# A change to a kernel

A Trainium2 kernel in Tile. Each change is traced through the code before it is run; then its result is given, and at the end why.

## The inputs

From the reference program:

~~~python
D_MODEL = 1024
BATCH = 1
SEQ = 256
DEPTH = 2
N_EVEN = (DEPTH + 1) // 2
N_ODD = DEPTH // 2
EPS = 1e-6
LRU_WIDTH = D_MODEL // 2
LRU_BLOCKS = 8
LRU_BLOCK = LRU_WIDTH // LRU_BLOCKS
CONV_W = 4
LRU_C = 8.0
FOX_HEADS = 8
FOX_HEAD_DIM = (D_MODEL // 2) // FOX_HEADS
FOX_WIDTH = FOX_HEADS * FOX_HEAD_DIM
Q_BLOCK = 128
EVEN_SPLITS = [LRU_WIDTH, 2 * LRU_WIDTH, 2 * LRU_WIDTH + FOX_WIDTH, 2 * LRU_WIDTH + 2 * FOX_WIDTH, 2 * LRU_WIDTH + 3 * FOX_WIDTH]
EVEN_IN = 2 * LRU_WIDTH + 3 * FOX_WIDTH + FOX_HEADS
GLA_HEADS = 4
GLA_DK = (D_MODEL // 2) // GLA_HEADS
GLA_DV = D_MODEL // GLA_HEADS
GLA_RANK = 16
GLA_TAU = 16.0
GLA_CHUNK = 64
GLA_KW = GLA_HEADS * GLA_DK
GLA_VW = GLA_HEADS * GLA_DV
ODD_SPLITS = [GLA_KW, 2 * GLA_KW, 2 * GLA_KW + GLA_VW, 2 * GLA_KW + 2 * GLA_VW]
ODD_IN = 2 * GLA_KW + 2 * GLA_VW + GLA_RANK
D_FF = 2816
N_EXPERTS = 8
TOP_K = 2
D_FF_EXPERT = 3584
kernel_name = "hybrid_rglru_fox_gla_moe"
~~~

The reference program's inputs, by name, type and shape:

~~~text
x: float32 [1, 256, 1024]
norm_mix: float32 [2, 1024]
norm_ffn: float32 [2, 1024]
norm_final: float32 [1024]
ev_w_in: float32 [1, 1024, 2568]
ev_conv_w: float32 [1, 4, 512]
ev_conv_b: float32 [1, 512]
ev_ga_w: float32 [1, 8, 64, 64]
ev_ga_b: float32 [1, 512]
ev_gx_w: float32 [1, 8, 64, 64]
ev_gx_b: float32 [1, 512]
ev_lambda: float32 [1, 512]
ev_f_b: float32 [1, 8]
ev_w_out: float32 [1, 1024, 1024]
ev_ffn_w1: float32 [1, 1024, 2816]
ev_ffn_w3: float32 [1, 1024, 2816]
ev_ffn_w2: float32 [1, 2816, 1024]
od_w_in: float32 [1, 1024, 3088]
od_gate_w2: float32 [1, 16, 512]
od_gate_b: float32 [1, 512]
od_head_norm: float32 [1, 1024]
od_w_out: float32 [1, 1024, 1024]
od_router: float32 [1, 1024, 8]
od_exp_w1: float32 [1, 8, 1024, 3584]
od_exp_w3: float32 [1, 8, 1024, 3584]
od_exp_w2: float32 [1, 8, 3584, 1024]
~~~

## The kernel

This version passes the check below. Parts that the changes do not touch are left out, as marked.

~~~python
from contextlib import ExitStack, contextmanager
import concourse.bass as bass
import concourse.tile as tile
from concourse import mybir
F32 = mybir.dt.float32
F32R = mybir.dt.float32r
BF16 = mybir.dt.bfloat16
U32 = mybir.dt.uint32
I32 = mybir.dt.int32
AF = mybir.ActivationFunctionType
ALU = mybir.AluOpType
AX = mybir.AxisListType
P = 128
T = 256
NB = T // P
D = 1024
KD = D // P
# ... lines 18 to 23 left out
E8 = 8
FE = 3584
NC_E = FE // 512
RAW = 3
# ... lines 28 to 31 left out
RAW_ORDER = "raw", "x1", "x2", "raw", "x0", "x3", "raw"
TOK_SUBS = 2
# ... lines 34 to 41 left out
def _build(ctx, tc, nc, a, out, dump, stop):
    V, S, G, PE, SP = nc.vector, nc.scalar, nc.gpsimd, nc.tensor, nc.sync
# ... lines 44 to 46 left out
    const = ctx.enter_context(pool("const"))
    sm = ctx.enter_context(pool("sm", 4))
    psT = ctx.enter_context(pool("psT", 2, space=PSUM))
    wraw = [ctx.enter_context(pool("wraw", RAW, "right"))]
# ... lines 51 to 73 left out
    def load(src, name, cuts=1, between=None):
        tag = "raw"
        if len(wraw) > 1:
            tag = RAW_ORDER[loads[0] % len(RAW_ORDER)]
            loads[0] += 1
        t = wraw[tag != "raw"].tile([P, 4096], F32, tag=tag, name=name)
        n = src.shape[-1] // cuts
        for i in range(cuts):
            d = SP.dma_start(t[:, i * n:(i + 1) * n], src[:, i * n:(i + 1) * n])
            if len(wraw) > 1:
                tc.keep_in_program_order(d)
            if between:
                between(i)
        return t
    def loose(ins):
        return ins
    def half_steps(raw, name, n=2, cuts=1):
        r, steps = [], []
        for i in range(n):
# ... lines 93 to 96 left out
            part = raw[:, i * 2048:(i + 1) * 2048]
            m = 2048 // cuts
            for c in range(cuts):
                c = slice(c * m, c * m + m)
                steps.append((h[:, c], l[:, c], part[:, c]))
            r.append((h, l))
        return r, steps
    def halves(raw, name, n=2, cuts=1, each=loose):
        r, steps = half_steps(raw, name, n, cuts)
        for step in steps:
            split(*step, each)
        return r
    def split(dh, dl, src, each=loose, copy=S.copy):
        h = each(copy(dh, src))
        each(V.tensor_sub(dl, src, dh.bitcast(F32)))
        return h
    def mm3(ps, st, mv, first, last, each=None):
        for i, (x, y) in enumerate(((0, 0), (0, 1), (1, 0))):
            m = PE.matmul(ps, st[x], mv[y], start=first and i == 0, stop=last and i == 2)
            if each:
                each(m)
    S.preload_act_table_set("natural_log_exp_and_others")
    res = const.tile([P, NB, D], F32, name="res")
    cm = const.tile([P, CM_N], F32, name="cm")
    pc = const.tile([P, PC_N], F32, name="pc")
    gnp = ctx.enter_context(pool("gnp"))
    def gain(i, q=S):
        g = gnp.tile([P, D], F32, tag="gn", name=f"gn{i}")
        q.dma_start(g, a["gn"][i:i + 1, :].to_broadcast([P, D]))
        return g
    g0 = gnp.tile([1, D], F32, tag="gn", name="gn0")
    SP.dma_start(g0, a["gn"][0:1, :])
    SP.dma_start(res[:, 0, :], a["x"][0:P, :])
    SP.dma_start(cm, a["cm"])
# ... lines 131 to 139 stand in the diff
        v = sm.tile([P, n], F32, tag="rv", name=f"{name}v")
        each(V.tensor_scalar(v, ss, scale, EPS, op0=ALU.mult, op1=ALU.add))
        if r is None:
            r = sm.tile([P, n], F32, tag="rs", name=f"{name}r")
        G.tensor_tensor(r, v, mh[:, 0:1].to_broadcast([P, n]), op=ALU.pow)
        return r
    nrm = ctx.enter_context(pool("nrm"))
    def norm_stat(x, name, each=loose):
        xn = nrm.tile([P, D], F32, tag="xn", name=f"{name}n")
        ss = sm.tile([P, 1], F32, tag="ss", name=f"{name}s")
        each(S.activation(xn, x, AF.Square, accum_out=ss))
        return xn, rstd_of(ss, 1, name, 1.0 / D, None, each)
    def norm_half(xn, x, r, g, half, each=loose):
        c = slice(half * 512, half * 512 + 512)
        each(V.scalar_tensor_tensor(xn[:, c], x[:, c], r, g[half], op0=ALU.mult, op1=ALU.mult))
    def norm(x, g, name):
        xn, r = norm_stat(x, name)
        V.scalar_tensor_tensor(xn, x, r, g, op0=ALU.mult, op1=ALU.mult)
        return xn
    def to_T(xn, dst, b, name, js=range(KD // 4), each=loose):
        for j in js:
            ps = pt_(f"{name}t{j}")
            for q in range(4):
                k = 4 * j + q
                each(PE.transpose(ps[:, q * P:(q + 1) * P], xn[:, k * P:(k + 1) * P], ident))
            v = ps.rearrange("p (q t) -> p q t", q=4)
            split(dst[0][:, 4 * j:4 * j + 4, b * P:(b + 1) * P], dst[1][:, 4 * j:4 * j + 4, b * P:(b + 1) * P], v, each)
# ... lines 167 to 169 left out
    def proj_S(ws, xT, evac, name, mid=None, each=None):
        for hf in range(2):
            H, L = ws[hf]
            H = H.rearrange("p (k c) -> p k c", k=KD)
            L = L.rearrange("p (k c) -> p k c", k=KD)
            ps = pj(f"{name}{hf}")
            for t in range(2):
                o = ps[:, t * T:(t + 1) * T]
                for k in range(KD):
                    c = slice(t * P, (t + 1) * P)
                    mm3(o, (H[:, k, c], L[:, k, c]), (xT[0][:, k, :], xT[1][:, k, :]), k == 0, k == KD - 1, each)
                if mid and hf and not t:
                    mid()
            evac(hf, ps.rearrange("p (t n) -> p t n", t=2))
    def proj_M(ws, xT, evac, name):
        for b in range(NB):
            c = slice(b * P, (b + 1) * P)
            for i, w in enumerate(ws):
                ps = pj(f"{name}{b}{i}")
                for k in range(KD):
                    H, L = (t.rearrange("p (k c) -> p k c", c=512)[:, k % 4, :] for t in w[k // 4])
                    mm3(ps, (xT[0][:, k, c], xT[1][:, k, c]), (H, L), k == 0, k == KD - 1)
                evac(b, i, ps)
    def proj_K(w, yT, k0, name):
        for b in range(NB):
            c = slice(b * P, (b + 1) * P)
            for half in range(2):
                ps = pj(f"{name}{b}{half}")
                for k in range(4):
                    H, L = (t.rearrange("p (k c) -> p k c", c=D)[:, k % 2, half * 512:half * 512 + 512] for t in w[k // 2])
                    mm3(ps, (yT[0][:, k0 + k, c], yT[1][:, k0 + k, c]), (H, L), k == 0, k == 3)
                resid(b, half, ps)
    def resid(b, half, ps):
        c = slice(half * 512, half * 512 + 512)
        return V.tensor_add(res[:, b, c], res[:, b, c], ps)
    def log1p_exp_neg_abs(o, z, e, u, each=loose):
        each(S.activation(e, z, AF.Abs))
        each(S.activation(e, e, AF.Exp, scale=-1.0))
        V.tensor_scalar(u, e, 1.0, None, op0=ALU.add)
        V.scalar_tensor_tensor(e, u, 1.0, e, op0=ALU.subtract, op1=ALU.subtract)
        each(S.activation(o, u, AF.Ln))
        each(S.activation(u, o, AF.Exp, scale=-1.0))
# ... lines 212 to 215 left out
    with banks(a=2, b=2, c=2):
        with pool("st") as st:
# ... lines 218 to 221 left out
            def warm(n, name):
                ps = pt_(name)
                for _ in range(n):
                    tc.keep_in_program_order(PE.matmul(ps, idle[:, :P], idle, start=True, stop=True))
            warm(WARM[0], "warm0")
            gains = [pa(f"pg{half}") for half in range(2)]
            for half in range(2):
                tc.keep_in_program_order(
                    PE.matmul(gains[half], ones, g0[:, half * 512:half * 512 + 512], start=True, stop=True))
            warm(WARM[1], "warm1")
        pin = tc.keep_in_program_order
        w, steps = half_steps(wv, "wv", cuts=2)
        for b in range(NB):
            x = res[:, b, :]
            xn, r = norm_stat(x, f"n0{b}", pin)
            if b:
                split(*steps[2], pin)
            for half in range(2):
                norm_half(xn, x, r, gains, half, pin)
            if not b:
                split(*steps[0], pin)
            to_T(xn, xT, b, f"n0{b}", each=pin)
            split(*steps[1 + 2 * b], pin)
        dump("xTh", xT[0]); dump("xTl", xT[1])
        with pool("ev") as ev:
# ... lines 247 to 261 left out
            V.tensor_scalar(sp[:, 1, :], lam, -1.0, 0.0, op0=ALU.mult, op1=ALU.max)
            V.tensor_add(sp[:, 2, :], sp[:, 0, :], sp[:, 1, :])
            V.tensor_scalar(sp[:, 3, :], sp[:, 2, :], 4.0, None, op0=ALU.mult)
            sp4 = sp[:, 3, :]
            psf = pb("psf")
            for k in range(KD):
                mm3(psf[:NR, :T], tuple(t[:, k].rearrange("p q c -> p (q c)") for t in wfs), (xT[0][:, k, :], xT[1][:, k, :]),
# ... lines 269 to 272 left out
            V.tensor_scalar(fz, psf[:NR, :T], pc[:NR, PC_FB:PC_FB + 1], None, op0=ALU.add)
# ... lines 274 to 276 left out
            V.tensor_tensor_scan(cs, ft, fl, 0.0, op0=ALU.mult, op1=ALU.add)
# ... lines 278 to 280 left out
            for q in (3, 4):
                V.scalar_tensor_tensor(cs, part, pc[:NR, PC_FM + q:PC_FM + q + 1], cs, op0=ALU.mult, op1=ALU.add)
# ... lines 283 to 285 left out
            V.tensor_scalar(ci, part, pc[:NR, PC_FM:PC_FM + 1], pc[:NR, PC_FM + 1:PC_FM + 2], op0=ALU.mult, op1=ALU.add)
            V.tensor_scalar(cj, part, pc[:NR, PC_FM + 2:PC_FM + 3], pc[:NR, PC_FM:PC_FM + 1], op0=ALU.mult, op1=ALU.add)
            rb = ev.tile([NR, H8, T], BF16, name="rb")
            for h in range(H8):
                V.tensor_scalar(rb[:, h, :], cj, cm[:NR, CM_DEL + h:CM_DEL + h + 1], None, op0=ALU.mult)
            gw = ev.tile([P, 2, 4, P], F32, tag="gw", name="gw")
            v = ev.tile([P, NB, 512], F32, name="v")
            proj_M([w], xT, lambda b, i, ps: S.copy(v[:, b, :], ps), "pv")
            identb = ev.tile([P, P], BF16, name="identb")
            tc.keep_in_program_order(V.tensor_copy(identb, ident))
            causb = ev.tile([P, P], BF16, name="causb")
            tc.keep_in_program_order(V.tensor_copy(causb, caus))
# ... lines 298 to 300 left out
            proj_S(wxr, xT, lambda hf, ps: S.copy(xr[:, 2 * hf:2 * hf + 2, 3:], ps), "pxr")
            def conv():
                xc = t4("xc")
                for t in range(4):
                    wj = lambda j: pc[:, PC_CONVW + 4 * t + j:PC_CONVW + 4 * t + j + 1]
                    V.tensor_scalar(xc[:, t, :], xr[:, t, 0:T], wj(0), pc[:, PC_CONVB + t:PC_CONVB + t + 1],
                                    op0=ALU.mult, op1=ALU.add)
                    for j in range(1, 4):
                        V.scalar_tensor_tensor(xc[:, t, :], xr[:, t, j:j + T], wj(j), xc[:, t, :],
                                               op0=ALU.mult, op1=ALU.add)
# ... lines 311 to 318 left out
            def put_y(hf, ps):
                pin(S.activation(yr[:, 2 * hf:2 * hf + 2, :], ps, AF.Gelu_apprx_tanh))
                if not hf:
                    split(*k_steps[0], pin)
            proj_S(wyr, xT, put_y, "pyr")
            rg, ig, qv = t4("rg"), t4("ig"), t4("qv")
            for t in range(4):
                ps = (pb, pt_)[t // 2](f"gg{t}")
                for q in range(2):
                    pin(PE.matmul(ps[:, q * T:(q + 1) * T], gw[:, q, t, :], xc[:, t, :], start=True, stop=True))
# ... lines 329 to 332 left out
            split(*k_steps[1], pin, V.tensor_copy)
# ... lines 334 to 342 left out
            def put_q(hf, ps):
                if not hf:
                    pin(S.activation(xc, rg, AF.Ln, bias=1.0))
                    pin(S.activation(xc, xc, AF.Exp, scale=-1.0))
                    for step in o_steps[:2]:
                        split(*step, pin, V.tensor_copy)
                for s in range(2):
                    r = slice(64 * s, 64 * s + 64)
                    pin(S.mul(qz[r, 2 * hf:2 * hf + 2, s, :], ps[r], 0.125))
            proj_S(wq, xT, put_q, "pq")
            pin(V.scalar_tensor_tensor(qv, rg, 1.0, xc, op0=ALU.add, op1=ALU.mult))
            pin(V.scalar_tensor_tensor(qv, qv, 2.0, xc, op0=ALU.subtract, op1=ALU.mult))
            pin(V.tensor_mul(ig, ig, qv))
            pin(V.scalar_tensor_tensor(ig, st, -2.0, ig, op0=ALU.mult, op1=ALU.mult))
            pin(V.scalar_tensor_tensor(rg, rg, 1.0, qv, op0=ALU.subtract, op1=ALU.mult))
            hl = qv
            for t in range(4):
                pin(V.tensor_tensor_scan(hl[:, t, :], rg[:, t, :], ig[:, t, :], 0.0, op0=ALU.mult, op1=ALU.add))
# ... lines 361 to 363 left out
            def scores(b, hp):
                n = P * (b + 1)
                pl = pa(f"pl{b}{hp}")
                for s in range(2):
                    o = pl[:, s * n:(s + 1) * n]
                    pin(PE.matmul(o, qz[:, hp, s, b * P:(b + 1) * P], kT[:, hp, 0:n], start=True, stop=False))
                    pin(PE.matmul(o, ci[:, b * P:(b + 1) * P], rb[:, 2 * hp + s, 0:n], start=False, stop=False))
                    pin(PE.matmul(o[:, n - P:n], identb, causb, start=False, stop=True))
# ... lines 372 to 381 left out
            def weights(p, sme, n):
                pin(V.reciprocal(sme, sme))
                for s in range(2):
                    pin(V.tensor_scalar(p[:, s * n:(s + 1) * n], p[:, s * n:(s + 1) * n], sme[:, s:s + 1], None, op0=ALU.mult))
                return p
            def turned(b, hp, p):
                n = 2 * P * (b + 1)
                pt = pt_(f"pt{b}{hp}")
                for i in range(2 * (b + 1)):
                    pin(PE.transpose(pt[:, i * P:(i + 1) * P], p[:, i * P:(i + 1) * P], ident))
                pT = ev.tile([P, 512], F32, tag="pT", name=f"pT{b}{hp}", bufs=2)
                pin(S.copy(pT[:, :n], pt[:, :n]))
                return pT
            def values(b, hp, pT):
                n = P * (b + 1)
                pv = pb(f"pv{b}{hp}")
                for s in range(2):
                    vc = slice((2 * hp + s) * 64, (2 * hp + s) * 64 + 64)
                    for j in range(b + 1):
                        pin(PE.matmul(pv[64 * s:64 * s + 64, 0:P], v[:, j, vc], pT[:, s * n + j * P:s * n + j * P + P],
                                      start=j == 0, stop=j == b))
                c = slice(b * P, b * P + P)
                return yb[0][:, hp, c], yb[1][:, hp, c], pv[:, :P]
            def out_part(w, yT, b, half, ps, ks):
                c = slice(b * P, (b + 1) * P)
                for k in ks:
                    H, L = (t.rearrange("p (k c) -> p k c", c=D)[:, k % 2, half * 512:half * 512 + 512] for t in w[k // 2])
                    mm3(ps, (yT[0][:, k, c], yT[1][:, k, c]), (H, L), k == 0, k == 3, pin)
            todo = [(b, hp) for b in range(NB) for hp in range(4)]
# ... lines 411 to 415 left out
            def early():
                for hf in range(2):
                    c = slice(2 * hf, 2 * hf + 2)
                    pin(V.tensor_mul(yr[:, c, :], yr[:, c, :], hl[:, c, :]))
                    pin(S.copy(ya[0][:, c, :], yr[:, c, :]))
                    ahead.append(exps(*scores(*todo[hf])))
                for hf in range(2):
                    c = slice(2 * hf, 2 * hf + 2)
                    pin(V.tensor_sub(ya[1][:, c, :], yr[:, c, :], ya[0][:, c, :].bitcast(F32)))
                for hf in range(2):
                    low(o_steps[2 + hf])
                    ahead[hf] = weights(*ahead[hf])
            def low(step):
                pin(V.tensor_sub(step[1], step[2], step[0].bitcast(F32)))
            def high(step):
                pin(S.copy(step[0], step[2]))
            for step in o_steps[2:]:
                high(step)
            proj_S(wk, xT, lambda hf, ps: pin(S.copy(kT[:, 2 * hf:2 * hf + 2, :], ps)), "pk", early)
# ... lines 435 to 439 left out
            for i, (b, hp) in enumerate(todo):
# ... lines 441 to 447 left out
                if i < 6:
                    p = scores(*todo[i + 2])
                if i == 6:
                    xn, r = norm_stat(res[:, 0, :], "n10", pin)
# ... lines 452 to 460 left out
                if i == 6:
                    pin(V.scalar_tensor_tensor(xn, res[:, 0, :], r, gains1, op0=ALU.mult, op1=ALU.mult))
# ... lines 463 to 477 left out
    with banks(a=2, b=4):
        gains = gains1
        xT = fT
        with pool("fn", 2) as fn:
            acc = {(b, half): pb(f"fy{b}{half}") for b in range(NB) for half in range(2)}
            def down(s, hid, w2, b, halfs=range(2), each=None):
                H, L = (t.rearrange("p (k c) -> p k c", c=D) for t in w2)
# ... lines 485 to 489 left out
            def up_tok(s, w, hid, b, mid=None):
                c = slice(b * P, b * P + P)
                ps = pa(f"pu{s}{b}")
                for hf in range(2):
                    H, L = (t.rearrange("p (k c) -> p k c", k=KD) for t in w[hf])
                    for k in range(KD):
                        mm3(ps[:, hf * T:(hf + 1) * T], (xT[0][:, k, c], xT[1][:, k, c]), (H[:, k, :], L[:, k, :]),
                            k == 0, k == KD - 1, pin)
                    if mid and not hf:
                        mid()
                hs = fn.tile([P, T], F32, tag="ht", name=f"ht{s}{b}")
                pin(S.activation(hs, ps[:, :T], AF.Silu))
                pin(V.tensor_mul(hs, hs, ps[:, T:]))
                def rest():
                    pt = pt_(f"pw{s}{b}")
                    for k in range(2):
                        pin(PE.transpose(pt[:, k * P:(k + 1) * P], hs[:, k * P:(k + 1) * P], ident))
                    split(hid[0][:, :, c], hid[1][:, :, c], pt[:, :T].rearrange("p (k t) -> p k t", k=2), pin)
# ... lines 508 to 511 left out
            def get_w(s, each=loose):
                ws[s] = f130 if s == 0 else halves(load(a["ffn13"][s], f"f13{s}"), f"f13{s}", each=each)
                hids[s] = new_hid(s)
            def get_w2(s):
                n = min(2, NSUB - s)
                for i, w in enumerate(halves(load(a["ffn2"][s // 2][:, :n * 2048], f"f2{s}"), f"f2{s}", n)):
# ... lines 518 to 521 left out
            split(*steps[0], pin)
            xn, r = norm_stat(res[:, 1, :], "n11", pin)
            pin(V.scalar_tensor_tensor(xn, res[:, 1, :], r, gains, op0=ALU.mult, op1=ALU.mult))
            split(*steps[1], pin)
# ... lines 526 to 528 left out
            rests.append(up_tok(1, ws[1], hids[1], 0, lambda: to_T(xn, xT, 1, "n11", each=pin)))
            for s in range(2):
                rests.append(up_tok(s, ws[s], hids[s], 1, turn))
            turn()
            todo = list(range(TOK_SUBS))
            for s in range(TOK_SUBS, NSUB):
                get_w(s)
                hs = fn.tile([P, 2, T], F32, tag="hs", name=f"hs{s}")
                def up(hf, ps, hs=hs, hid=hids[s]):
                    if hf == 0:
                        S.activation(hs, ps, AF.Silu)
                    else:
                        V.tensor_mul(hs, hs, ps)
                        split(hid[0], hid[1], hs)
                proj_S(ws[s], xT, up, f"pf{s}", turn if rests else None)
                while todo and todo[0] < NSUB - LAST_SUBS and (len(todo) > 1 or s > TOK_SUBS):
                    d = todo.pop(0)
# ... lines 546 to 551 left out
                todo.append(s)
            for d in todo:
# ... lines 554 to 560 left out
            for b in range(NB):
                for i, d in enumerate(todo):
                    for half in range(2):
                        down(d, hids[d], w2s[d], b, (half,), pin)
                        if d == todo[-1]:
                            pin(resid(b, half, acc[b, half]))
                    if not b and i == 0:
                        split(*o_steps[0], pin)
                    if b and i == 0:
                        pin(V.scalar_tensor_tensor(xn, res[:, 0, :], r, gains2, op0=ALU.mult, op1=ALU.mult))
                        split(*o_steps[1], pin)
                    if b and i == 1:
                        to_T(xn, oT, 0, "n20", each=pin)
                        pin(S.copy(o_steps[2][0], o_steps[2][2]))
                xn, r = norm_stat(res[:, b, :], f"n2{b}", pin)
# ... lines 576 to 580 left out
    pin = tc.keep_in_program_order
    xT = oT
    def high(step):
        pin(S.copy(step[0], step[2]))
    def low(step):
        pin(V.tensor_sub(step[1], step[2], step[0].bitcast(F32)))
    def mov(w, b, ps, ks=range(KD)):
        c = slice(b * P, (b + 1) * P)
        for k in ks:
            H, L = (t.rearrange("p (k c) -> p k c", c=512)[:, k % 4, :] for t in w[k // 4])
            mm3(ps, (xT[0][:, k, c], xT[1][:, k, c]), (H, L), k == 0, k == KD - 1, pin)
    with pool("od") as od:
# ... lines 593 to 602 left out
        pin(S.dma_start(wr, a["odr"]))
# ... lines 604 to 617 left out
        def value(b, i, ps):
            return pin(S.copy(v[:, b, i * 512:i * 512 + 512], ps))
        low(o_steps[2])
        ps = pj("pov00")
        mov(ov0, 0, ps)
        pin(V.scalar_tensor_tensor(xn, res[:, 1, :], r, gains2, op0=ALU.mult, op1=ALU.mult))
        split(*o_steps[3], pin)
        split(wls[0], wls[1], wl, pin)
        value(0, 0, ps)
        ps = pj("pov01")
        mov(ov1, 0, ps, range(4))
        to_T(xn, xT, 1, "n21", each=pin)
        mov(ov1, 0, ps, range(4, KD))
        last = value(0, 1, ps)
        with tc.issue_after(last.ins):
# ... lines 633 to 637 left out
        ps = pj("pov10")
# ... lines 639 to 641 left out
        for k in range(KD):
            mm3(psl[:16, :T], (wls[0][:, k, :], wls[1][:, k, :]), (xT[0][:, k, :], xT[1][:, k, :]), k == 0, k == KD - 1, pin)
# ... lines 644 to 646 left out
        for hp in range(2):
            pz = pb(f"pz{hp}")
            for s in range(2):
                h = 2 * hp + s
                pin(PE.matmul(pz[:, s * T:(s + 1) * T], gw2[:, h * P:(h + 1) * P], lr, start=True, stop=True))
            for s in range(2):
                h = 2 * hp + s
                pin(V.tensor_scalar(z[:, h, :], pz[:, s * T:(s + 1) * T], pc[:, PC_GATEB + h:PC_GATEB + h + 1], None, op0=ALU.add))
        mov(ov0, 1, ps, range(6, KD))
        pin(S.activation(t1, z, AF.Abs))
        pin(S.activation(t1, t1, AF.Exp, scale=-1.0))
        pin(V.tensor_scalar(t2, t1, 1.0, None, op0=ALU.add))
        pin(V.scalar_tensor_tensor(t1, t2, 1.0, t1, op0=ALU.subtract, op1=ALU.subtract))
        value(1, 0, ps)
        split(*steps[1], pin)
        pin(S.activation(bc, t2, AF.Ln))
        pin(S.activation(t2, bc, AF.Exp, scale=-1.0))
        ps = pj("pov11")
# ... lines 665 to 667 left out
        split(*q_steps[0], pin)
        pin(V.scalar_tensor_tensor(z, z, 0.0, bc, op0=ALU.min, op1=ALU.subtract))
        for h in range(GH):
            pin(V.tensor_tensor_scan(bc[:, h, :], keep, z[:, h, :], 0.0, op0=ALU.mult, op1=ALU.add))
# ... lines 672 to 679 left out
        pin(S.activation(eb, bc, AF.Exp, scale=tau))
        pin(S.activation(en, bc, AF.Exp, scale=-tau))
        pin(S.activation(el, z, AF.Exp, scale=tau))
        low(q_steps[1])
        def swish(b, half, ps):
            c = slice(half * 512, half * 512 + 512)
# ... lines 686 to 695 left out
        def put_q(hf, ps):
            o = slice(2 * hf, 2 * hf + 2)
            pin(V.scalar_tensor_tensor(qd[:, o, :], ps, float(P) ** -0.5, eb[:, o, :], op0=ALU.mult, op1=ALU.mult))
            if hf == 0:
                for step in k_steps:
                    split(*step, pin)
            split(*g_steps[hf], pin)
        def put_k(hf, ps):
            o = slice(2 * hf, 2 * hf + 2)
            pin(V.tensor_mul(ki[:, o, :], en[:, o, :], ps))
            pin(V.tensor_mul(ks[:, o, :], el[:, o, :], ps))
            split(*o0_steps[hf], pin)
# ... lines 708 to 711 left out
        def inner(b):
            ps = pt_(f"pks{b}")
            c = slice(b * P, b * P + P)
            for h in range(GH):
                pin(PE.transpose(ps[:, h * P:(h + 1) * P], ks[:, h, c], ident))
            pin(S.copy(kst[:, b], ps.rearrange("p (h c) -> p h c", h=GH)))
            ps = pt_(f"psc{b}")
            for h in range(GH):
                pin(PE.matmul(ps[:, h * P:(h + 1) * P], ki[:, h, c], qd[:, h, c], start=True, stop=True))
# ... lines 721 to 723 left out
        def states(n):
            r, b = slice(GC * (n % 2), GC * (n % 2) + GC), n // 2
            for h in range(GH):
                ps = (pb, pt_)[h % 2](f"pst{h}{n}")
                pin(PE.matmul(ps[:, :T], kst[r, b, h, :], v[r, b, h * T:(h + 1) * T], start=True, stop=True))
                if n == 0:
                    pin(S.copy(st[0][:, h, :], ps[:, :T]))
                else:
                    pin(V.scalar_tensor_tensor(st[n][:, h, :], st[n - 1][:, h, :], eb[:, h, n * GC + GC - 1:n * GC + GC],
                                               ps[:, :T], op0=ALU.mult, op1=ALU.add))
        yT = pairT(act, "gT", "xT")
        def heads(b):
            pss = []
            for hp in range(2):
                ps = pj(f"pgo{b}{hp}")
                pss.append(ps)
                for s in range(2):
# ... lines 741 to 743 left out
                    if b:
                        pin(PE.matmul(q, sT[:, b, h, :], vh, start=True, stop=False))
                    for i in range(2):
                        n = 2 * b + i
                        c = slice(GC * i, GC * i + GC)
                        if not b:
                            pin(PE.matmul(q[c, :], sT[:, b, h, c], vh, start=True, stop=n == 0))
                        if n:
                            pin(PE.matmul(q[c, :], qd[:, h, n * GC:n * GC + GC], st[n - 1][:, h, :], start=False, stop=True))
# ... lines 753 to 755 left out
        def head_norm(b, pss, r):
            o = sg[:, b, :]
            for h in range(GH):
                c = slice(h * T, h * T + T)
                pin(V.scalar_tensor_tensor(o[:, c], pss[h // 2][:, (h % 2) * T:(h % 2) * T + T], r[:, h:h + 1],
                                           o[:, c], op0=ALU.mult, op1=ALU.mult))
# ... lines 762 to 764 left out
        pin(V.tensor_mul(wr, wr, pc[:, PC_G3:PC_G3 + KD].unsqueeze(2).to_broadcast([P, KD, E8])))
        pin(V.tensor_copy(triub, triu))
        pin(G.memset(onesb, 1.0))
# ... lines 768 to 792 left out
        acc = {}
        def out_part(i, w, b, half, ks=range(4)):
            if (b, half) not in acc:
                acc[b, half] = pj(f"poo{b}{half}")
            c = slice(b * P, b * P + P)
            for k in ks:
                H, L = (t.rearrange("p (k c) -> p k c", c=D)[:, k % 2, half * 512:half * 512 + 512] for t in w[k // 2])
                mm3(acc[b, half], (yT[0][:, 4 * i + k, c], yT[1][:, 4 * i + k, c]), (H, L),
                    i == 0 and k == 0, i == 1 and k == 3, pin)
        for half in range(2):
            out_part(0, oo0, 0, half)
        to_T(sg[:, 1, :], yT, 1, "go1", each=pin)
    gains = gain(3)
    mo = ctx.enter_context(pool("mo"))
    xs = mo.tile([P, NB, D], F32, name="xs")
    gates = mo.tile([P, NB, E8], F32, name="gates")
    pos = mo.tile([P, NB, E8], F32, name="pos")
    cnt = mo.tile([1, E8 + 1], I32, name="cnt")
    iota = cm[:, CM_IOTA:CM_IOTA + P]
    iota8 = cm[:, CM_I8:CM_I8 + 8]
    sel = mo.tile([P, NB, E8], BF16, name="sel")
    mx = mo.tile([P, NB, 8], F32, name="mx8")
# ... lines 815 to 826 stand in the diff
    def slots(pp, e, name):
        pt = ex.tile([P, T], F32R, tag="pt", name=f"{name}pt")
        ps = pt_(f"{name}p")
        for b in range(NB):
            PE.transpose(ps[:, b * P:(b + 1) * P], pp[:, b, :], ident)
        for b in range(NB):
            PE.matmul(ps[:, T:T + E8], pp[:, b, :], gates[:, b, :], start=b == 0, stop=b == NB - 1)
        S.copy(pt, ps[:, :T])
        gs = sm.tile([P, 1], F32, tag="gs", name=f"{name}s")
        V.tensor_copy(gs, ps[:, T + e:T + e + 1])
        return gs, pt
    def gather(pp, blocks, pss):
        for b in blocks:
            for j in range(KD // 4):
                for q in range(4):
                    c = slice((4 * j + q) * P, (4 * j + q) * P + P)
                    yield PE.matmul(pss[j][:, q * P:(q + 1) * P], xs[:, b, c], pp[:, b, :],
# ... lines 844 to 850 stand in the diff
        pss = [pa(f"ga{e}{j}") for j in range(2)]
        for _ in gather(pp, range(NB), pss):
            pass
        for j in range(2):
# ... lines 855 to 862 stand in the diff
        def out_done(b, half):
            c = slice(half * 512, half * 512 + 512)
            pin(resid(b, half, acc[b, half]))
            pin(S.activation(ex.tile([P, 512], BF16, tag="pt", name=f"n3j{b}{half}"), res[:, b, c], AF.Square,
                             accum_out=s3[:, b, half:half + 1]))
        def out_gain(b, half):
            c = slice(half * 512, half * 512 + 512)
            pin(V.tensor_mul(xs[:, b, c], res[:, b, c], gains[:, c]))
        def out_scale(b):
            ss = sm.tile([P, 1], F32, tag="ss", name=f"n3s{b}")
            pin(V.tensor_add(ss, s3[:, b, 0:1], s3[:, b, 1:2]))
            rstd_of(ss, 1, f"n3{b}", 1.0 / D, rs3[:, b:b + 1])
            return pin(S.activation(xs[:, b, :], xs[:, b, :], AF.Copy, scale=rs3[:, b:b + 1]))
        def route_T(b, j):
            ps = pt_(f"n3t{b}{j}")
            for q in range(4):
                k = 4 * j + q
                pin(PE.transpose(ps[:, q * P:(q + 1) * P], res[:, b, k * P:(k + 1) * P], ident))
            mT[b, j] = (nrm if j else ex).tile([P, 4, P], F32, tag="xn" if j else "hid", name=f"mT{b}{j}")
            pin(S.copy(mT[b, j], ps.rearrange("p (q t) -> p q t", q=4)))
        def logits(b, j):
            if j == 0:
                plg[b] = pb(f"plg{b}")
            for k in range(4 * j, 4 * j + 4):
                pin(PE.matmul(plg[b][:, :E8], mT[b, j][:, k % 4, :], wr[:, k, :], start=k == 0, stop=k == KD - 1))
        def top2(b):
            lg = plg[b][:, :E8]
# ... lines 890 to 892 left out
            pin(V.tensor_tensor(oh[:, b], iota8.unsqueeze(1).to_broadcast([P, 2, E8]),
                                mi[:, 0:2].unsqueeze(2).to_broadcast([P, 2, E8]), op=ALU.is_equal))
            pin(V.tensor_add(sel[:, b, :], oh[:, b, 0, :], oh[:, b, 1, :]))
        def count(b):
            ps = pb(f"pcs{b}")
            if b:
                pin(PE.matmul(ps[:, :E8], onesb, sel[:, 0, :], start=True, stop=False))
            pin(PE.matmul(ps[:, :E8], triub, sel[:, b, :], start=b == 0, stop=True))
            pin(V.tensor_mul(pos[:, b, :], ps[:, :E8], sel[:, b, :]))
            return onehots(0, 0, "oh0", pp, (b,), pin)
# ... lines 903 to 905 left out
        pp = ex.tile([P, NB, P], F32, tag="pp", name="oh0pp")
# ... lines 907 to 909 left out
        first = [m000]
        for half in range(2):
# ... lines 912 to 914 left out
        for half in range(2):
# ... lines 916 to 923 left out
        for half in range(2):
# ... lines 925 to 935 left out
        g0 = gather(pp, range(NB), pss)
        count(0)
# ... lines 938 to 943 left out
        out_gain(1, 1)
        logits(1, 0)
        fill(2)
        logits(1, 1)
        scaled = out_scale(1)
        low(steps[2])
        top2(1)
        fill(4)
        count(1)
        low(steps[3])
        xe = expert_in(0)
        for j in range(2):
            fill(4)
            pin(gathered(j, pss[j], xe))
        following = pp, xe
        dump("h3", res); dump("pos", pos)
    stage.__exit__(None, None, None)
    if stop == 3:
        spare.__exit__(None, None, None)
        return done()
    spare.__exit__(None, None, None)
    wraw.append(ctx.enter_context(pool("wrawx", 1, "right")))
# ... lines 966 to 971 stand in the diff
            pin(V.tensor_scalar(w[:, 0:2], mx[:, b, 0:2], mx[:, b, 0:1], rs3[:, b:b + 1], op0=ALU.subtract, op1=ALU.mult))
            pin(S.activation(w[:, 0:2], w[:, 0:2], AF.Exp, accum_out=w[:, 2:3]))
            V.reciprocal(w[:, 3:4], w[:, 2:3])
            V.tensor_scalar(w[:, 0:2], w[:, 0:2], w[:, 3:4], None, op0=ALU.mult)
            V.tensor_scalar(gates[:, b, :], oh[:, b, 0, :], w[:, 0:1], None, op0=ALU.mult)
# ... lines 977 to 987 stand in the diff
        yh, yl = y2[:, 0, :], y2[:, 1, :]
        each(S.activation(yh, py[half], AF.Copy, scale=gs))
        each(V.scalar_tensor_tensor(yl, py[half], gs, yh.bitcast(F32), op0=ALU.mult, op1=ALU.subtract))
        return yh, yl
    def scatter(pt, y2, half, name, each=loose):
        pss = [pt_(f"{name}{b}{half}") for b in range(NB)]
        for b in range(NB):
            each(PE.matmul(pss[b], pt[:, b * P:(b + 1) * P], y2[0], start=True, stop=False))
        for b in range(NB):
            each(PE.matmul(pss[b], pt[:, b * P:(b + 1) * P], y2[1], start=False, stop=True))
            each(resid(b, half, pss[b]))
    def combine(gs, pt, py, name):
        for half in range(2):
            scatter(pt, gated(gs, py, half, name), half, name)
    def hidden_T(hs, name, each):
        ps = pt_(f"{name}t")
        for q in range(4):
            each(PE.transpose(ps[:, q * P:(q + 1) * P], hs[:, q * P:(q + 1) * P], ident))
# ... lines 1006 to 1023 stand in the diff
    def final_part(half, each=loose):
        c = slice(half * 512, half * 512 + 512)
        for b in range(NB):
            each(S.activation(hid, res[:, b, c], AF.Square, accum_out=fs[b][:, half:half + 1]))
            if not half:
                G.tensor_tensor(rg[:, b, :], res[:, b, c], g4[:, c], op=ALU.mult)
    def final_out():
        each = tc.keep_in_program_order
        y = gnp.tile([P, NB, 512], F32, tag="gn", name="y")
        rs = []
        for b in range(NB):
            ss = sm.tile([P, 1], F32, tag="ss", name=f"nf{b}")
            each(V.tensor_add(ss, fs[b][:, 0:1], fs[b][:, 1:2]))
            rs.append(rstd_of(ss, 1, f"nf{b}", 1.0 / D))
        for b in range(NB):
            S.activation(rg[:, b, :], rg[:, b, :], AF.Copy, scale=rs[b])
            each(V.scalar_tensor_tensor(y[:, b, :], res[:, b, 512:], rs[b], g4[:, 512:], op0=ALU.mult, op1=ALU.mult))
            SP.dma_start(out[b * P:(b + 1) * P, 0:512], rg[:, b, :])
            SP.dma_start(out[b * P:(b + 1) * P, 512:], y[:, b, :])
    def down_w(prev):
# ... lines 1044 to 1078 stand in the diff
                else:
# ... lines 1080 to 1115 stand in the diff
            pp = onehots(e, P, f"voh{e}")
            g = slots(pp, e, f"vsl{e}")
            xy = act.tile([P, 2, D], F32, tag="xTl", name=f"vx{e}")
            xg = xy[:, 0, :].rearrange("p (k s) -> p k s", k=KD)
            pss = [pa(f"vga{e}{j}") for j in range(2)]
            for _ in gather(pp, range(NB), pss):
                pass
            for j in range(2):
                V.tensor_copy(xg[:, 4 * j:4 * j + 4, :], pss[j].rearrange("p (q s) -> p q s", q=4))
            ya = xy[:, 1, :]
            V.memset(ya, 0.0)
            with tc.For_i(0, NC_E, 1) as c:
                ph = []
                for i in range(2):
                    w = load(a["moe"][e, bass.ds(c, 1), i][0], f"vm{i}{e}").rearrange("p (k c) -> p k c", c=512)
                    ps = pa(f"vph{i}{e}")
                    for k in range(KD):
                        PE.matmul(ps, xg[:, k, :], w[:, k, :], start=k == 0, stop=k == KD - 1)
                    ph.append(ps)
                hs = hid
                S.activation(hs, ph[0], AF.Silu)
                V.tensor_mul(hs, hs, ph[1])
                pt4 = pb(f"vt{e}")
                for q in range(4):
                    PE.transpose(pt4[:, q * P:(q + 1) * P], hs[:, q * P:(q + 1) * P], ident)
                hT = gnp.tile([P, 512], F32, tag="gn", name=f"vhT{e}")
                V.tensor_copy(hT, pt4)
                w = load(a["moe"][e, bass.ds(c, 1), 2][0], f"vm2{e}").rearrange("p (h k c) -> p h k c", h=2, k=4)
                for half in range(2):
                    o = slice(half * 512, half * 512 + 512)
                    ps = pb(f"vpy{e}{half}")
                    for k in range(4):
                        PE.matmul(ps, hT[:, k * P:(k + 1) * P], w[:, half, k, :], start=k == 0, stop=k == 3)
                    V.tensor_add(ya[:, o], ya[:, o], ps)
            combine(*g, [ya[:, 0:512], ya[:, 512:]], f"vcb{e}")
        for half in range(2):
# ... lines 1152 to 1165 left out
def pack(x, norm_mix, norm_ffn, norm_final, ev_w_in, ev_conv_w, ev_conv_b, ev_ga_w, ev_ga_b, ev_gx_w, ev_gx_b,
# ... lines 1167 to 1172 left out
    xr, yr, q, k, v, fl = (w[:, s] for s in (slice(0, 512), slice(512, 1024), slice(1024, 1536), slice(1536, 2048),
                                             slice(2048, 2560), slice(2560, 2568)))
# ... lines 1175 to 1177 left out
    for i, g in enumerate((ev_ga_w[0], ev_gx_w[0])):
        for n in range(8):
            s = slice(64 * (n % 2), 64 * (n % 2) + 64)
# ... lines 1181 to 1196 left out
    r["gn"] = np.stack([norm_mix[0], norm_ffn[0], norm_mix[1], norm_ffn[1], norm_final, od_head_norm[0]])
# ... lines 1198 to 1217 left out
    r["odr"] = np.ascontiguousarray(od_router[0].reshape(KD, P, E8).transpose(1, 0, 2))
    moe = np.empty((E8, NC_E, 3, P, 4096), f)
    for i, w in enumerate((od_exp_w1[0], od_exp_w3[0])):
        moe[:, :, i].reshape(E8, NC_E, P, KD, 512)[:] = w.reshape(E8, KD, P, NC_E, 512).transpose(0, 3, 2, 1, 4)
    moe[:, :, 2].reshape(E8, NC_E, P, 2, 4, 512)[:] = od_exp_w2[0].reshape(E8, NC_E, 4, P, 2, 512).transpose(0, 1, 3, 4, 2, 5)
# ... lines 1223 to 1239 left out
~~~

## The check

Each version is built for the chip and then run in the instruction-level simulator with its race detector on. The run must end, and the outputs must be finite and agree with the reference within bounds. A version can fail by a data race, a semaphore race, a deadlock, NaN or inf, wrong values, a read of memory that it has not written, or a refusal by the build. The simulator fills memory that was never written with NaN and refuses most reads of bytes that still belong to an earlier tile. Tile gives a tile its slot at its first write; tiles of one tag take their slots in the order in which the code first writes them, while other ready work may be reordered; a deadlock over slots is found when the kernel is built.

## Change 1, to the kernel above

~~~diff
--- before.py
+++ after.py
@@ -131,9 +131,10 @@
     wv = load(a["evin"][0], "wv", 4, between=lambda i: i == 1 and SP.dma_start(res[:, 1, :], a["x"][P:T, :]))
     SP.dma_start(pc, a["pc"])
     ident = cm[:, CM_ID:CM_ID + P]
-    triub = const.tile([P, P], BF16, name="triub")
     onesb = const.tile([P, P], BF16, name="onesb")
-    wr = const.tile([P, KD, E8], F32, name="wr")
+    tw = const.tile([P, 2, 64], F32, tag="tw", name="tw")
+    triub = tw[:, 0].bitcast(BF16)
+    wr = tw[:, 1].rearrange("p (k e) -> p k e", k=KD)
     mh = const.tile([P, 1], F32, name="mh")
     V.memset(mh, -0.5)
     def rstd_of(ss, n, name, scale, r=None, each=loose):
@@ -815,12 +816,18 @@
     oh = mo.tile([P, NB, 2, E8], F32, name="oh8")
     rs3 = mo.tile([P, NB], F32, name="rs3")
     ex = ctx.enter_context(pool("ex"))
+    flags = {}
+    back = mo.tile([P, E8], F32, name="back")
     def onehots(e, off, name, pp=None, blocks=range(NB), each=loose):
         if pp is None:
             pp = ex.tile([P, NB, P], F32, tag="pp", name=f"{name}pp")
         for b in blocks:
             if off:
                 each(V.tensor_scalar(pp[:, b, :], iota, float(off), pos[:, b, e:e + 1], op0=ALU.add, op1=ALU.is_equal))
+            elif e in flags:
+                each(V.tensor_scalar(pp[:, b, 0:64], iota[:, 0:64], pos[:, b, e:e + 1], None, op0=ALU.is_equal))
+                each(V.tensor_scalar(pp[:, b, 64:], iota[:, 64:], back[:, e:e + 1], pos[:, b, e:e + 1],
+                                     op0=ALU.add, op1=ALU.is_equal))
             else:
                 each(V.tensor_scalar(pp[:, b, :], iota, pos[:, b, e:e + 1], None, op0=ALU.is_equal))
         return pp
@@ -844,7 +851,7 @@
                                     start=b == 0 and q == 0, stop=b == NB - 1 and q == 3)
     def gathered(j, ps, xe):
         k = slice(4 * j, 4 * j + 4)
-        return split(xe[0][:, k, :], xe[1][:, k, :], ps.rearrange("p (q s) -> p q s", q=4))
+        return split(xe[:, k, :, 0], xe[:, k, :, 1], ps.rearrange("p (q s) -> p q s", q=4))
     def tokens(e):
         pp = onehots(e, 0, f"oh{e}")
         xe = expert_in(e)
@@ -855,8 +862,7 @@
             gathered(j, pss[j], xe)
         return pp, xe
     def expert_in(e):
-        xe = act.tile([P, 2, KD, P], F32R, tag=("xTh", "xTl")[e % 2], name=f"xe{e}")
-        return xe[:, 0], xe[:, 1]
+        return act.tile([P, KD, P, 2], F32R, tag=("xTh", "xTl")[e % 2], name=f"xe{e}")
     if True:
         mT = {}
         s3 = sm.tile([P, NB, 2], F32, tag="w2", name="s3")
@@ -966,6 +972,7 @@
     wraw[1].tile([P, 4096], F32, tag="x0", name="x0")
     ctx.enter_context(banks(b=3, a=3))
     hid = ex.tile([P, 512], F32, tag="hid", name="hid")
+    moved = []
     def route_rest():
         for b in range(NB):
             w = sm.tile([P, 4], F32, tag="w2", name=f"w2{b}")
@@ -977,11 +984,19 @@
             V.scalar_tensor_tensor(gates[:, b, :], oh[:, b, 1, :], w[:, 1:2], gates[:, b, :], op0=ALU.mult, op1=ALU.add)
         ps = pb("pcnt")
         for b in range(NB):
-            PE.matmul(ps[0:1, :E8], onesb[:, 0:1], sel[:, b, :], start=b == 0, stop=b == NB - 1)
+            PE.matmul(ps[:, :E8], onesb, sel[:, b, :], start=b == 0, stop=b == NB - 1)
         cf = sm.tile([1, E8 + 1], F32, tag="cf", name="cf")
         V.tensor_copy(cf[:, :E8], ps[0:1, :E8])
         V.tensor_reduce(cf[:, E8:], cf[:, :E8], axis=AX.X, op=ALU.max)
         V.tensor_copy(cnt, cf)
+        V.tensor_scalar(back, ps[:, :E8], 64.5, -64.0, op0=ALU.is_lt, op1=ALU.mult)
+        shift = const.tile([P, P], F32R, tag="tw", name="shift")
+        V.memset(shift.bitcast(F32), 0.0)
+        V.tensor_copy(shift[:, 0::2], ident[:, 1::2])
+        for e in range(1, E8):
+            flags[e] = nc.values_load(cnt[0:1, e:e + 1], engines=(mybir.EngineType.PE,), min_val=0, max_val=T,
+                                      skip_runtime_bounds_check_because="a count of T tokens")
+        moved.append(shift)
         dump("gates", gates)
     def gated(gs, py, half, name, each=loose):
         y2 = nrm.tile([P, 2, 512], F32R, tag="xn", name=f"{name}y{half}")
@@ -1006,18 +1021,41 @@
         return ps
     def hidden(ps, name, hT=None):
         if hT is None:
-            hT = gnp.tile([P, 2, 4, P], F32R, tag="gn", name=name)
-        hT = hT[:, 0], hT[:, 1]
-        split(hT[0], hT[1], ps.rearrange("p (q s) -> p q s", q=4))
+            hT = gnp.tile([P, 4, 2, P], F32R, tag="gn", name=name)
+        split(hT[:, :, 0], hT[:, :, 1], ps.rearrange("p (q s) -> p q s", q=4))
         return hT
-    def expert_down(c, hT, w2, py, between=None):
-        for half in range(2):
-            if half and between:
-                between()
-            H, L = (t.rearrange("p (k c) -> p k c", c=512) for t in w2[half])
-            for k in range(4):
-                mm3(py[half], (hT[0][:, k, :], hT[1][:, k, :]), (H[:, k, :], L[:, k, :]),
-                    c == 0 and k == 0, c == NC_E - 1 and k == 3, tc.keep_in_program_order if between else None)
+    def products(e, todo, extra=None):
+        pin = tc.keep_in_program_order
+        def three():
+            for ps, t, w, first, last in todo:
+                mm3(ps, t, w, first, last, pin)
+        if e not in flags:
+            return three()
+        with tc.If(flags[e] > 64) as cmp:
+            three()
+        with cmp.Else():
+            for i, (ps, t, w, first, last) in enumerate(todo):
+                t = t[2]
+                pin(PE.matmul(ps, t, w[0], start=first, stop=False))
+                if extra and i == len(todo) - 1:
+                    pin(PE.matmul(ps, t, w[1], start=False, stop=last))
+                    extra(pin)
+                else:
+                    for c in (slice(0, 256), slice(256, 512)):
+                        pin(PE.matmul(ps[:, c], t, w[1][:, c], start=False, stop=last and c.start > 0))
+    def tok_k(xe, k):
+        return xe[:, k, :, 0], xe[:, k, :, 1], xe[:, k, 0:64, :].rearrange("p s x -> p (s x)")
+    def hid_k(hT, k):
+        return hT[:, k, 0], hT[:, k, 1], hT[:, k].rearrange("p x s -> p (x s)")[:, 0::2]
+    def fold(ps, name):
+        r = corr[0][:, len(corr) - 1, :]
+        corr.append(r)
+        S.copy(r, ps)
+        return lambda pin=loose: pin(PE.matmul(ps, moved[0], r, start=False, stop=True, skip_group_check=True))
+    def expert_down(e, hT, w2, py, c, half):
+        H, L = (t.rearrange("p (k c) -> p k c", c=512) for t in w2[half])
+        products(e, [(py[half], hid_k(hT, k), (H[:, k, :], L[:, k, :]), c == 0 and k == 0, c == NC_E - 1 and k == 3)
+                     for k in range(4)])
     prev, g = None, {}
     def cuts_of(n):
         return CUTS if n >= E8 * NC_E - FINE else 1
@@ -1044,35 +1082,34 @@
         e, c, _, _ = prev
         cuts = cuts_of(NC_E * e + c + 1)
         return halves(load(a["moe"][e, c, 2], f"m2{e}{c}", cuts), f"m2{e}{c}", cuts=cuts)
-    def flush(prev, w2, between=None):
-        e, c, hT, py = prev
-        if (e, c) == (E8 - 1, NC_E - 1):
-            final_down(hT, w2, py, *g[e])
-        else:
-            expert_down(c, hT, w2, py, between)
-            if c == NC_E - 1:
-                combine(*g[e], py, f"cb{e}")
     def final_down(hT, w2, py, gs, pt):
         each = tc.keep_in_program_order
         for half in range(2):
             H, L = (t.rearrange("p (k c) -> p k c", c=512) for t in w2[half])
-            for k in range(4):
-                if half and k == 3:
-                    scatter(pt, y2, 0, "cbl", each)
-                mm3(py[half], (hT[0][:, k, :], hT[1][:, k, :]), (H[:, k, :], L[:, k, :]), False, k == 3, each)
+            todo = [(py[half], hid_k(hT, k), (H[:, k, :], L[:, k, :]), False, k == 3) for k in range(4)]
+            if half:
+                products(E8 - 1, todo[:3])
+                scatter(pt, y2, 0, "cbl", each)
+                products(E8 - 1, todo[3:])
+            else:
+                products(E8 - 1, todo)
             y2 = gated(gs, py, half, "cbl", each)
             if half:
                 final_part(0, each)
         scatter(pt, y2, 1, "cbl", each)
         final_part(1, each)
         final_out()
+    corr = []
     for e in range(E8):
         pp, xe = following
         for c in range(NC_E):
             if c == NC_E - 1 and e < E8 - 1:
                 following = tokens(e + 1)
-            ph = []
+            end = (e, c) == (E8 - 1, NC_E - 1)
+            ph, folds = [], []
             each = tc.keep_in_program_order if e * NC_E + c < PINNED else loose
+            if e in flags:
+                corr[:] = [nrm.tile([P, 2, 512], F32R, tag="xn", name=f"corr{e}{c}")]
             for i in range(2):
                 if first:
                     w = first.pop()
@@ -1080,36 +1117,44 @@
                     cuts = cuts_of(NC_E * e + c)
                     w = halves(load(a["moe"][e, c, i], f"m{i}{e}{c}", cuts), f"m{i}{e}{c}", cuts=cuts, each=each)
                 ps = pa(f"ph{i}{e}{c}")
+                todo = []
                 for hf in range(2):
                     H, L = (t.rearrange("p (k c) -> p k c", c=512) for t in w[hf])
-                    for kk in range(4):
-                        k = 4 * hf + kk
-                        mm3(ps, (xe[0][:, k, :], xe[1][:, k, :]), (H[:, kk, :], L[:, kk, :]), k == 0, k == KD - 1)
+                    todo += [(ps, tok_k(xe, 4 * hf + kk), (H[:, kk, :], L[:, kk, :]), hf + kk == 0, hf + kk == 4)
+                             for kk in range(4)]
+                products(e, todo, folds[0] if folds else None)
+                if e in flags:
+                    folds.append(fold(ps, f"cr{i}{e}{c}"))
                 ph.append(ps)
             w2 = down_w(prev) if prev else None
             hs = hid
             each(S.activation(hs, ph[0], AF.Silu))
+            if prev:
+                expert_down(prev[0], prev[2], w2, prev[3], prev[1], 0)
+            if folds:
+                with tc.If(flags[e] < 65):
+                    folds[1]()
             each(V.tensor_mul(hs, hs, ph[1]))
-            tps, last = [], None
-            if (e, c) == (E8 - 1, NC_E - 1):
+            last = None
+            if end:
                 fin = act.tile([P, 2, D], F32, tag="xTh", name="fin")
                 g4, rg = fin[:, 0, :], fin[:, 1, :].rearrange("p (b c) -> p b c", b=NB)
                 S.dma_start(g4, a["gn"][4:5, :].to_broadcast([P, D]))
                 fs = [sm.tile([P, 2], F32, tag="fs", name=f"fs{b}") for b in range(NB)]
-                last = wraw[0].tile([P, 2, 4, P], F32R, tag="raw", name="hTlast")
-                flush(prev, w2, lambda: tps.append(hidden_T(hs, f"hT{e}{c}", tc.keep_in_program_order)))
-            else:
-                if prev:
-                    flush(prev, w2)
-                tps.append(hidden_T(hs, f"hT{e}{c}", loose))
+                last = wraw[0].tile([P, 4, 2, P], F32R, tag="raw", name="hTlast")
+            if prev:
+                expert_down(prev[0], prev[2], w2, prev[3], prev[1], 1)
+                if prev[1] == NC_E - 1:
+                    combine(*g[prev[0]], prev[3], f"cb{prev[0]}")
+            tp = hidden_T(hs, f"hT{e}{c}", loose)
             if c == 1:
                 if e == 0:
                     route_rest()
                 g[e] = slots(pp, e, f"sl{e}")
             if c == 0:
                 py = [pb(f"py{e}{half}") for half in range(2)]
-            prev = (e, c, hidden(tps[0], f"hT{e}{c}", last), py)
-    flush(prev, down_w(prev))
+            prev = (e, c, hidden(tp, f"hT{e}{c}", last), py)
+    final_down(prev[2], down_w(prev), prev[3], *g[E8 - 1])
     over = nc.values_load(cnt[0:1, E8:E8 + 1], min_val=0, max_val=T)
     with tc.If(over > P):
         for e in range(E8):
~~~

### Trace

1. Hunks in order.
 - `triub` and `wr` become views of one 512-byte const tile `tw`, tag "tw".
 - `onehots` gains a branch for `e in flags` that reads a new tile `back`.
 - `gathered` and `expert_in` interleave high and low in `xe[P, KD, P, 2]`.
 - `route_rest` counts on all 128 rows and writes `back`, `shift` (tag "tw") and seven PE registers.
 - `hidden` gives hT the layout `[P, 4, 2, P]`.
 - `products`, `fold`, `tok_k` and `hid_k` are new, with `If`/`Else` on PE. `expert_down` is now per half.
 - `final_down` is rewritten over `products`, and the expert loop is reordered. New `corr` tiles use tag "xn" of `nrm`.

2. Does "tw" have writers before its readers? `pin(S.dma_start(wr, a["odr"]))` fills `tw[:, 1]`, 64 fp32 seen as 8x8. `V.tensor_copy(triub, triu)` fills `tw[:, 0]`, 64 fp32 seen as 128 bf16. Together they take 512 bytes. `shift` is `[P, P]` F32R, also 512 bytes, and takes the same slot at its memset. The last readers of the old views are `logits` (wr) and `count` (triub), both written before `route_rest`. Tile makes the memset wait for them, and no printed line uses either view afterwards. Closed.

3. What does `shift` hold? It is zero, then `shift[:, 0::2] = ident[:, 1::2]`, so column 2s has its one in row 2s+1 (column 0 in row 1, column 126 in row 127). As stationary operand it gives out[2s] = r[2s+1] and out[odd] = 0. The memset covers all 128 columns, so no NaN fill is left.

4. Is the short first product right? `tok_k` gives `xe[:, k, 0:64, :]` flattened to 128 columns: column 2s is high of slot s, column 2s+1 its low. The else arm multiplies by H, then by L, so row 2s holds xh(H+L) and row 2s+1 holds xl(H+L). The fold adds row 2s+1 to row 2s. F32R rounding in `r` touches only the small low row, since the other rows meet zeros. This gives the three products plus low times low, which costs no accuracy. Odd rows stay finite.

5. Is the second product consistent? `hT[:, k]` flattens to 256 columns, and `[0::2]` takes 64 high columns 0, 2, ..., 126 and then 64 low ones. Row s of py is the high part of slot s, and row 64+s its low part. The scatter must then send row 64+s to the token of slot s. `onehots` compares `iota[64+s] + back` with pos; with back = -64 that is iota[s]. Both rows therefore get the same token and the same gate from `slots`, and the scatter adds them. Could an unselected token, pos 0, match? pos is an inclusive count times `sel`, starting at 1, and the overflow form `iota + P == pos` means iota starts at 1, so column 64 compares 1. No match.

6. Do the threshold tests agree? `back` uses count < 64.5, the arms use `> 64`, the fold uses `< 65`. At 64: back -64, else arm, fold. At 65: back 0, three products, no fold. All three use the same column sums: `onesb` as 128-wide stationary gives every row the count, and row 0 feeds `cnt`.

7. When does `flags` exist? `route_rest` runs at e=0, c=1. `tokens(1)` is called at e=0, c=6, so pp for e=1 and later uses `back` after it is written. Key 0 is never set, so expert 0 always takes `three()`; at (1,0) `expert_down(prev[0], ...)` passes 0. Consistent at both ends.

8. Accumulation flags. `hf + kk == 0` holds only for the first of eight and `hf + kk == 4` only for (1,3). In the else arm the start covers the whole bank, and the 256-column pieces only accumulate; stop falls on the second piece, as `gather` also closes a bank from its last quarter. The fold follows with start=False. By the Trainium skill's PSUM page, the bits stay set until the next first matmul over that bank, and `ph[0]` and `ph[1]` are separate `pa` tiles, so the fold adds.

9. Does the first fold always run before Silu? `folds[0]` is the last instruction of the else arm for i=1, written before `S.activation(hs, ph[0])`. The second fold stands before the `tensor_mul` that reads `ph[1]`. Each `S.copy(r, ps)` reads the bank before the fold writes it, and Tile tracks these accesses, so the engines do not meet in one bank.

10. Can tag "xn" deadlock? Take one slot. At (1,0): corr10 is written by fold 0 and fold 1 and last read by `folds[1]`. Then `expert_down` half 1 and `combine` write y2 half 0, scatter, y2 half 1, scatter. At (1,1), corr11 waits for that scatter, whose operands py, pt and y2 are all earlier. At the end, corr76 precedes `final_down`. Code order equals need order. The indices `len(corr) - 1` are 0 then 1, both inside `[P, 2, 512]`.

11. PSUM slots: b=3 holds two py plus `pcnt` at e=0; `pcnt` is released after `back` and `cnt`. Tag a=3 at c=6 carries ga, ga, ph, ph; the fourth waits only for `gathered`, which needs no later matmul. The pinned products wait for loads and `hidden` of the previous chunk, both earlier. No cycle.

12. Operand legality. `back` and `pos` are both fp32 pointer scalars. Strided F32R stationary operands are element-aligned; the skill does not say that a step of 2 is refused. PE-only registers meet PE-only bodies in every new `If`. Pinning inside an `If` and `skip_group_check` rest on unseen code. Growth is 32 bytes for `back`.

13. `final_down`: `products(todo[:3])`, scatter of y2 half 0, then `todo[3:]` with stop at k = 3. y2 was made in the half 0 trip, so the name exists. hTlast has the new layout, and `hid` is rewritten by `final_part` only after its transposes, by tracked dependency.

14. Weighing: no step produced a fault. The riskiest new access is the conditional fold into an already closed bank. It is closed by `start=False` on set bits and `skip_group_check=True`, with the complementary tests `> 64` and `< 65`. Some doubt remains about the builder's treatment of pinned instructions in branches. The forecast is a pass.

Verdict before the run: it passes the check (chance of passing: 74 in 100).

### Result

The version passed the check.

## Why change 1 passed

A near version was refused by the build:

~~~text
AssertionError: matmul: the stationary operand (lhsT) lowers to [[2048, 128], [128, 2], [1, 64]], which must be a [K, M] pattern with exactly one free dimension (got 3 dims including the partition dim); slice or rearrange lhsT so its free dims merge (the compiler back end: "RHS AP can only have one free dimension")
  line 1121, in _build: products(e, todo, folds[0] if folds else None)
  line 1033, in products: return three()
  line 1031, in three: mm3(ps, (t[:, 0::2], t[:, 1::2]), w, first, last, pin)
  line 115, in mm3: m = PE.matmul(ps, st[x], mv[y], start=first and i == 0, stop=last and i == 2)
~~~

From that version to this one:

~~~diff
--- before.py
+++ after.py
@@ -852,5 +852,5 @@
     def gathered(j, ps, xe):
         k = slice(4 * j, 4 * j + 4)
-        return split(xe[:, k, 0::2], xe[:, k, 1::2], ps.rearrange("p (q h s) -> p q h s", q=4, h=2))
+        return split(xe[:, k, :, 0], xe[:, k, :, 1], ps.rearrange("p (q s) -> p q s", q=4))
     def tokens(e):
         pp = onehots(e, 0, f"oh{e}")
@@ -863,5 +863,5 @@
         return pp, xe
     def expert_in(e):
-        return act.tile([P, KD, 4, 64], F32R, tag=("xTh", "xTl")[e % 2], name=f"xe{e}")
+        return act.tile([P, KD, P, 2], F32R, tag=("xTh", "xTl")[e % 2], name=f"xe{e}")
     if True:
         mT = {}
@@ -992,6 +992,6 @@
         V.tensor_scalar(back, ps[:, :E8], 64.5, -64.0, op0=ALU.is_lt, op1=ALU.mult)
         shift = const.tile([P, P], F32R, tag="tw", name="shift")
-        V.memset(shift[:, 64:].bitcast(F32), 0.0)
-        V.tensor_copy(shift[:, 0:64], ident[:, 64:])
+        V.memset(shift.bitcast(F32), 0.0)
+        V.tensor_copy(shift[:, 0::2], ident[:, 1::2])
         for e in range(1, E8):
             flags[e] = nc.values_load(cnt[0:1, e:e + 1], engines=(mybir.EngineType.PE,), min_val=0, max_val=T,
@@ -1022,6 +1022,6 @@
     def hidden(ps, name, hT=None):
         if hT is None:
-            hT = gnp.tile([P, 4, 4, 64], F32R, tag="gn", name=name)
-        split(hT[:, :, 0::2], hT[:, :, 1::2], ps.rearrange("p (q h s) -> p q h s", q=4, h=2))
+            hT = gnp.tile([P, 4, 2, P], F32R, tag="gn", name=name)
+        split(hT[:, :, 0], hT[:, :, 1], ps.rearrange("p (q s) -> p q s", q=4))
         return hT
     def products(e, todo, extra=None):
@@ -1029,5 +1029,5 @@
         def three():
             for ps, t, w, first, last in todo:
-                mm3(ps, (t[:, 0::2], t[:, 1::2]), w, first, last, pin)
+                mm3(ps, t, w, first, last, pin)
         if e not in flags:
             return three()
@@ -1036,5 +1036,5 @@
         with cmp.Else():
             for i, (ps, t, w, first, last) in enumerate(todo):
-                t = t[:, 0:2]
+                t = t[2]
                 pin(PE.matmul(ps, t, w[0], start=first, stop=False))
                 if extra and i == len(todo) - 1:
@@ -1044,4 +1044,8 @@
                     for c in (slice(0, 256), slice(256, 512)):
                         pin(PE.matmul(ps[:, c], t, w[1][:, c], start=False, stop=last and c.start > 0))
+    def tok_k(xe, k):
+        return xe[:, k, :, 0], xe[:, k, :, 1], xe[:, k, 0:64, :].rearrange("p s x -> p (s x)")
+    def hid_k(hT, k):
+        return hT[:, k, 0], hT[:, k, 1], hT[:, k].rearrange("p x s -> p (x s)")[:, 0::2]
     def fold(ps, name):
         r = corr[0][:, len(corr) - 1, :]
@@ -1051,5 +1055,5 @@
     def expert_down(e, hT, w2, py, c, half):
         H, L = (t.rearrange("p (k c) -> p k c", c=512) for t in w2[half])
-        products(e, [(py[half], hT[:, k], (H[:, k, :], L[:, k, :]), c == 0 and k == 0, c == NC_E - 1 and k == 3)
+        products(e, [(py[half], hid_k(hT, k), (H[:, k, :], L[:, k, :]), c == 0 and k == 0, c == NC_E - 1 and k == 3)
                      for k in range(4)])
     prev, g = None, {}
@@ -1083,5 +1087,5 @@
         for half in range(2):
             H, L = (t.rearrange("p (k c) -> p k c", c=512) for t in w2[half])
-            todo = [(py[half], hT[:, k], (H[:, k, :], L[:, k, :]), False, k == 3) for k in range(4)]
+            todo = [(py[half], hid_k(hT, k), (H[:, k, :], L[:, k, :]), False, k == 3) for k in range(4)]
             if half:
                 products(E8 - 1, todo[:3])
@@ -1117,5 +1121,5 @@
                 for hf in range(2):
                     H, L = (t.rearrange("p (k c) -> p k c", c=512) for t in w[hf])
-                    todo += [(ps, xe[:, 4 * hf + kk], (H[:, kk, :], L[:, kk, :]), hf + kk == 0, hf + kk == 4)
+                    todo += [(ps, tok_k(xe, 4 * hf + kk), (H[:, kk, :], L[:, kk, :]), hf + kk == 0, hf + kk == 4)
                              for kk in range(4)]
                 products(e, todo, folds[0] if folds else None)
@@ -1138,5 +1142,5 @@
                 S.dma_start(g4, a["gn"][4:5, :].to_broadcast([P, D]))
                 fs = [sm.tile([P, 2], F32, tag="fs", name=f"fs{b}") for b in range(NB)]
-                last = wraw[0].tile([P, 4, 4, 64], F32R, tag="raw", name="hTlast")
+                last = wraw[0].tile([P, 4, 2, P], F32R, tag="raw", name="hTlast")
             if prev:
                 expert_down(prev[0], prev[2], w2, prev[3], prev[1], 1)
~~~

The change could most easily have broken at the stationary operands that pick high and low parts out of one interleaved tile. The matmul demands a `[K, M]` pattern with exactly one free dimension; that rule comes from the message.

The near version kept 64-wide blocks and passed `t[:, 0::2]`, which lowers to `[[2048, 128], [128, 2], [1, 64]]`: two runs of 64 with a gap, which cannot merge. It was refused in `three()`, at the first product of the expert loop.

In the passing version `xe` is `[P, KD, P, 2]`, so `xe[:, k, :, 0]` is one free dimension, step 2, count 128, and `xe[:, k, 0:64, :].rearrange("p s x -> p (s x)")` is 128 contiguous columns. `hT[:, k, 0]` is 128 contiguous columns, and `hT[:, k].rearrange("p x s -> p (x s)")[:, 0::2]` is step 2, count 128.

The new layout puts slot s in rows 2s and 2s+1 of the first product, so the shift had to follow: `V.tensor_copy(shift[:, 0::2], ident[:, 1::2])` adds row 2s+1 to row 2s. In the second product the `[0::2]` view gives 64 high and 64 low rows, which `back` = -64 maps to the same tokens.

The trace in hindsight. The forecast was right. Steps 4 and 5 carry the values; step 12 is where the near version's rule belongs, and it mentioned only alignment and step 2, not the count of free dimensions. The views in steps 4 and 5 do show one free dimension each.

Step 4 is false in "F32R rounding in `r` touches only the small low row, since the other rows meet zeros": `S.copy(r, ps)` rounds all 128 rows, and only the 64 odd rows have a nonzero column in `shift`; the even rows are rounded but multiplied by zero, so its conclusion stands.

Step 8 says that stop falls on the second 256-column piece; that is false for `ph[1]`, where `folds[0]` is passed as `extra` and the last product is one 512-column matmul that carries the stop itself. Step 10 assumed one slot for `nrm`, whose count is not printed; the counts in step 11 are printed in `banks(b=3, a=3)`. The result settles the doubts about pinned instructions inside `If` and about `skip_group_check` for the build, and in the simulator for the arms that the inputs took, which are not printed; on a chip, not run.

To carry over. When a change interleaves two parts in one tile, write out each matmul stationary slice as step and count pairs and check that its free dimensions merge into one; then check that the row order it yields matches the matrix that recombines the rows.
